# A change to a kernel

A Trainium2 kernel in raw Bass. Each change is traced through the code before it is run; then its result is given, and at the end why.

## The inputs

From the reference program:

~~~python
D_MODEL = 1024
BATCH = 1
SEQ = 512
DEPTH = 2
N_MIXERS = 2
RWKV_HEAD_SIZE = 64
RWKV_HEADS = D_MODEL // RWKV_HEAD_SIZE
DECAY_LORA = 64
AAA_LORA = 64
GATE_LORA = 160
GN_EPS = 64e-5
N_SHIFT_BRANCHES = 6
POOL_WINDOWS = (2, 4, 8, 16)
POOL_GROUPS = 4
POOL_GROUP_WIDTH = D_MODEL // POOL_GROUPS
PEER_HEADS = 8
N_KEYS = 128
N_EXPERTS = N_KEYS * N_KEYS
PEER_TOPK = 16
PEER_DK = 256
PEER_DK_HALF = PEER_DK // 2
PEER_BLOCK = 128
ALPHA = (2 * DEPTH) ** 0.25
BETA = (8 * DEPTH) ** -0.25
LN_EPS = 1e-5
N_MOD = 6
kernel_name = 'hybrid_rwkv7_pool_peer_deepnorm_adaln'
_drawn_inputs = setup_inputs
def setup_inputs(seed: int = 0) -> dict:
    key = jax.random.key(seed)
    ks = list(jax.random.split(key, 32))
    D = D_MODEL
    n_rwkv = (DEPTH + 1) // 2
    n_pool = DEPTH // 2
    H, N = RWKV_HEADS, RWKV_HEAD_SIZE
    return {
        'x': _normal(ks[0], (BATCH, SEQ, D), 1.0),
        'c': _normal(ks[1], (BATCH, D), 1.0),
        'ada_w': _normal(ks[2], (DEPTH, D, N_MOD * D), D ** -0.5),
        'ada_b': _normal(ks[3], (DEPTH, N_MOD * D), 0.02),
        'ln_g': 1.0 + _normal(ks[4], (DEPTH, 2, D), 0.05),
        'ln_b': _normal(ks[5], (DEPTH, 2, D), 0.02),
        'rw_mu': jax.random.uniform(ks[6], (n_rwkv, N_SHIFT_BRANCHES, D), jnp.float32),
        'rw_w_rkv': _normal(ks[7], (n_rwkv, 3, D, D), D ** -0.5),
        'rw_w0': jax.random.uniform(ks[8], (n_rwkv, D), jnp.float32, -6.0, -1.0),
        'rw_w1': _normal(ks[9], (n_rwkv, D, DECAY_LORA), 0.5 * D ** -0.5),
        'rw_w2': _normal(ks[10], (n_rwkv, DECAY_LORA, D), 0.5 * DECAY_LORA ** -0.5),
        'rw_a0': _normal(ks[11], (n_rwkv, D), 0.1),
        'rw_a1': _normal(ks[12], (n_rwkv, D, AAA_LORA), D ** -0.5),
        'rw_a2': _normal(ks[13], (n_rwkv, AAA_LORA, D), AAA_LORA ** -0.5),
        'rw_g1': _normal(ks[14], (n_rwkv, D, GATE_LORA), D ** -0.5),
        'rw_g2': _normal(ks[15], (n_rwkv, GATE_LORA, D), GATE_LORA ** -0.5),
        'rw_k_k': 0.85 + _normal(ks[16], (n_rwkv, D), 0.05),
        'rw_k_a': 1.0 + _normal(ks[17], (n_rwkv, D), 0.05),
        'rw_r_k': _normal(ks[18], (n_rwkv, H, N), 0.1),
        'rw_lnx_g': 1.0 + _normal(ks[19], (n_rwkv, D), 0.05),
        'rw_lnx_b': _normal(ks[20], (n_rwkv, D), 0.02),
        'rw_w_o': _normal(ks[21], (n_rwkv, D, D), BETA * D ** -0.5),
        'pl_w_in': _normal(ks[22], (n_pool, D, D), D ** -0.5),
        'pl_w_grp': _normal(ks[23], (n_pool, POOL_GROUPS, POOL_GROUP_WIDTH, POOL_GROUP_WIDTH), POOL_GROUP_WIDTH ** -0.5),
        'pl_scale': 1.0 + _normal(ks[24], (n_pool, D), 0.1),
        'pl_w_out': _normal(ks[25], (n_pool, D, D), BETA * D ** -0.5),
        'pe_w_q': _normal(ks[26], (DEPTH, D, PEER_HEADS * PEER_DK), D ** -0.5),
        'pe_keys': _normal(ks[27], (DEPTH, PEER_HEADS, 2, N_KEYS, PEER_DK_HALF), PEER_DK_HALF ** -0.5),
        'pe_u': _normal(ks[28], (DEPTH, N_EXPERTS, D), D ** -0.5),
        'pe_v': _normal(ks[29], (DEPTH, N_EXPERTS, D), BETA),
    }
def setup_inputs(seed=0):
    import zlib
    import numpy as np
    out = dict(_drawn_inputs(seed))
    spreads = {}
    factors = {'rw_w1': 2.95, 'rw_w2': 3.056, 'rw_a0': 3.197, 'rw_lnx_g': 3.126, 'rw_lnx_b': 4.54}
    for name, (base, spread) in spreads.items():
        noise = np.random.default_rng([zlib.crc32(name.encode()), seed]).standard_normal(out[name].shape)
        drawn = base * np.exp(spread * noise) if base else spread * noise
        out[name] = __import__('jax').numpy.asarray(drawn.astype(out[name].dtype))
    for name, factor in factors.items():
        out[name] = (out[name] * factor).astype(out[name].dtype)
    return out
~~~

## The kernel

This version passes the check below. Parts that the changes do not touch are left out, as marked.

~~~python
from contextlib import ExitStack
import concourse.bass as bass
from concourse import mybir
F32 = mybir.dt.float32
F32R = mybir.dt.float32r
U32 = mybir.dt.uint32
ALU = mybir.AluOpType
ACT = mybir.ActivationFunctionType
AX = mybir.AxisListType
P = 128
HEAD = 64
TOPK = 16
POOL_WINDOWS = (2, 4, 8, 16)
DEPTH = 2
# ... lines 15 to 17 left out
N_MOD = 6
LOG_DECAY = -float(2.718281828459045 ** -0.5)
LOWEST = -3.0e38
class Chain:
    def __init__(self, eng, sem, per=0):
        self.eng, self.sem, self.per, self.base, self.n, self.turn = eng, sem, per, 0, 0, None
# ... lines 24 to 26 left out
    def send(self, ins):
        ins.then_inc(self.sem, 1)
        self.n += 1
# ... lines 30 to 34 left out
    def enter(self, turn, first=0):
# ... lines 36 to 39 left out
def hold(eng, spare):
    eng.sem_inc(spare, 1)
def signals(nc, ctx, prefix):
    made = []
    def sem(name):
        made.append(nc.alloc_semaphore(prefix + name))
        return made[-1]
    def end():
        nc.clear_and_free_semaphores(made)
# ... lines 49 to 54 left out
    def __call__(self, name, shape, dtype=F32):
# ... lines 56 to 64 left out
FIRST_MODS = 2
BESIDE_PRODUCTS = DEPTH * N_MOD - FIRST_MODS
AT_COND, AT_BIAS = 88, 96
COLS = AT_BIAS + DEPTH * N_MOD * 8
SCAN_LEVELS = 5
HALF_P = P // 2
def scan_views(held):
    at, views = 0, {}
# ... lines 73 to 77 left out
def turn_x(pe, const, x_sb, banks, x_loaded, x_turned, h_made):
    TT, KT = x_sb.shape[1], x_sb.shape[2] // P
    for k in range(KT):
        if k >= 2:
            pe.wait_ge(h_made, k - 1)
        for t in range(TT):
            if k == 0 and x_loaded is not None:
                pe.wait_ge(x_loaded[t], 16)
            mm = pe.transpose(banks[k % 2][:, t * P:(t + 1) * P], x_sb[:, t, k * P:(k + 1) * P], const["ident"][:])
        mm.then_inc(x_turned, 1)
def modulate(nc, dve, const, layer, which, banks, hT, at, x_turned, h_made):
    KT, S = hT.shape[1], 512
    for k in range(KT):
        dve.wait_ge(x_turned, k + 1)
        col = (layer * N_MOD + which) * KT + k
        shift, scale = const["modT"][:, col:col + 1], const["modT"][:, col + KT:col + KT + 1]
        nc.vector.tensor_scalar(hT[:, k, at:at + S], banks[k % 2][:, 0:S], scale, shift, ALU.mult,
                                ALU.add).then_inc(h_made, 1)
def phase_rwkv_products(nc, const, arena, rw, xT, p, cols_in, const_in, heads_in, scan_in, ada, mod_rows):
    with ExitStack() as ctx:
        sem = signals(nc, ctx, "rwp_")
        KT, S = xT.shape[1], xT.shape[2]
        D = KT * P
        TT = S // P
        HALF = D // 2
        DL, AL, GL = p["w1"].shape[1], p["a1"].shape[1], p["g1"].shape[1]
        GR = GL - P
        NH = D // HEAD
        modT, ones = const["modT"], const["ones"]
        cols = const["cols"]
# ... lines 108 to 189 stand in the diff
            sp.wait_ge(held_loaded, 16)
            sp.wait_ge(rows_stored, 16)
# ... lines 192 to 198 stand in the diff
                pool.dma_start(mod_w[:, n % NM], ada[FIRST_MODS + n // KT, n % KT]).then_inc(mod_loaded[n % NM], 16)
        @block.vector
        def _(dve):
            v = nc.vector
            ch = Chain(dve, sem("dve"))
            v.memset(tw[DL:DL + 1, :], 1.0).then_inc(row_made, 1)
            v.memset(hT[:, :, 0:1], 0.0).then_inc(pad_made, 1)
# ... lines 206 to 241 stand in the diff
                if k == 0:
                    if n >= 2 * KT:
                        dve.wait_ge(mod_summed, n // KT - 1)
                    v.tensor_scalar(acc, mod_w[:, n % NM], cond[:, 0:1], None, ALU.mult).then_inc(mod_used, 1)
                else:
# ... lines 247 to 273 stand in the diff
            ch(v.tensor_copy(modT[:, two:], raw[:, two:]))
            for layer in range(DEPTH):
                for n in (1, 4):
                    m = layer * N_MOD + n
                    if m >= FIRST_MODS:
                        of_m = modT[:, m * KT:(m + 1) * KT]
                        ch(v.tensor_scalar(of_m, of_m, 1.0, None, ALU.add))
            dve.wait_ge(raw_turned, 1)
# ... lines 282 to 294 stand in the diff
                for k in range(KT):
# ... lines 296 to 364 stand in the diff
                take(R0 + m, rw["rT"][:, m], ACT.Copy)
            for m in range(KT):
# ... lines 367 to 394 stand in the diff
    with ExitStack() as ctx:
        sem = signals(nc, ctx, "scan_")
        KT, TT = D // P, S // P
        NH = D // HEAD
        RH = NH // 2
        RT = RH * HEAD // P
        STREAMS, SH = 2, RH // 2
        RD = RH * HEAD
        H = HALF_P
        ROUNDS = 2 * TT
        CENTRE = -LOG_DECAY * P / 2
        LV = SCAN_LEVELS
        cols, ident = const["cols"], const["ident"]
        c_kk, c_ka, c_rk = cols[:, 64:72], cols[:, 72:80], cols[:, 80:88]
        held = scan_views(rw["held"])
        masks, pairs = held["masks"], held["pairs"]
        levels = held["levels"].rearrange("p (n q) -> p n q", q=H)
        n16, to_heads = rw["n16"], held["spread"][0:NH].rearrange("h (m q) -> h m q", q=P)
        half_of = [slice(0, H), slice(H, P)]
        other = [slice(H, P), slice(0, H)]
        AR = arena("AR", [P, KT, 2, P])
        BT, KS = arena("BT", [P, KT, P]), arena("KS", [P, KT, P])
# ... lines 417 to 452 left out
        yc_made, sq_made, var_made, dev_made = sem("yc"), sem("sq"), sem("var"), sem("dev")
        rstd_made, y_finished = sem("rstd"), sem("y_finished")
        wo_loaded = [sem(f"wo{k}_loaded") for k in range(KT)]
# ... lines 456 to 464 left out
        def finish_y(eng, ch, K):
# ... lines 466 to 472 left out
            eng.tensor_tensor(rw["g"][:, c, rd], rw["g"][:, c, rd], yc[:], ALU.mult).then_inc(y_finished, 1)
        @block.sync
        def _(sp):
# ... lines 476 to 480 left out
            for k in range(KT):
                sp.dma_start(w_o["raw"][:, k], w_out[k * P:(k + 1) * P, :]).then_inc(wo_loaded[k], 16)
        @block.gpsimd
        def _(pool):
            g = nc.gpsimd
            ch = Chain(pool, sem("pool"))
            def prepare_keys(K):
# ... lines 488 to 492 left out
                    ins = g.tensor_scalar(t0[:, m], rw["kT"][:, n, c * P:(c + 1) * P], c_kk[:, n:n + 1], None, ALU.mult)
# ... lines 494 to 498 left out
                    ins = g.tensor_scalar(factor[:, m], rw["aT"][:, n, c * P:(c + 1) * P], c_ka[:, n:n + 1], omka[:, n:n + 1],
                                          ALU.mult, ALU.add)
                ins.then_inc(factor_made, 1)
                pool.wait_ge(factor_made, 2 * K + 1)
                g.tensor_tensor(factor[:], factor[:], chunk("kT", K), ALU.mult).then_inc(factor_made, 1)
# ... lines 504 to 520 left out
            for k in range(SPLIT_EARLY):
                pool.wait_ge(wo_rounded, k + 1)
                g.tensor_tensor(w_o["lo"][:, k], w_o["raw"][:, k], w_o["hi"][:, k].bitcast(F32), ALU.subtract).then_inc(wo_split, 1)
        @block.vector
        def _(dve):
# ... lines 526 to 542 left out
                ch(v.tensor_tensor(t1[:], t0[:], chunk("aT", K), ALU.mult))
# ... lines 544 to 558 left out
            def take_pairs(K, s):
                mine = slice(SH * s, SH * s + SH)
                dve.wait_ge(m4_made, RH * K + SH * (s + 1))
                for h in range(2):
                    part = half_of[h]
                    ins = v.tensor_tensor(pm[part, mine], m4[part, K % 2, mine, part],
# ... lines 565 to 577 left out
            def take_variance(K):
                dve.wait_ge(sq_made, K + 1)
                ch(v.tensor_reduce(st2[:], heads(ysq[:]), AX.X, ALU.add))
                v.tensor_scalar(st2[:], st2[:], 1.0 / HEAD, GN_EPS, ALU.mult, ALU.add).then_inc(var_made, 1)
            def invert_deviation(K):
                dve.wait_ge(dev_made, K + 1)
                v.reciprocal(st2[:], st2[:]).then_inc(rstd_made, 1)
            def add_state(K):
# ... lines 586 to 588 left out
                for h in range(2):
                    part = half_of[h]
# ... lines 591 to 630 left out
        def _(act):
# ... lines 632 to 705 left out
        def _(pe):
# ... lines 707 to 721 left out
            def sum_bonus(K):
# ... lines 723 to 726 left out
                for m in range(RT):
                    for h in range(2):
                        part = half_of[h]
                        mm = pe.matmul(bonB[part, 2 * m:2 * m + 2], rkp[:, m, part], rk_sum[:, RT * r + m], start=True, stop=True,
                                       skip_group_check=True)
# ... lines 732 to 740 left out
            def begin(K, s):
                pe.wait_ge(m4_made, RH * K + SH * (s + 1))
                for b in range(2):
                    pe.matmul(XY[s][:, b, 0:SH * H], identR[:], eyeR[:].rearrange("p i q -> p (i q)"), start=True, stop=False,
                              skip_group_check=True)
                pe.wait_ge(pm_made, STREAMS * K + (s + 1))
                for i in range(SH):
                    j = SH * s + i
                    for h in range(2):
                        part = half_of[h]
                        pe.matmul(tB[s][part, 0, i], pm[part, j], ident[part, part], start=False, stop=True, skip_group_check=True)
                    for h in range(2):
                        part = half_of[h]
                        mm = pe.matmul(tB[s][other[h], 1, i], ident[part, part], pm[part, j], start=False, stop=True,
                                       skip_group_check=True)
                mm.then_inc(d_done, 1)
            def level(K, n):
                before = STREAMS * LV * K + STREAMS * n
                for s in range(STREAMS):
                    pe.wait_ge(d_taken, before + (s + 1))
                    for i in range(SH):
                        j = SH * s + i
                        for h in range(2):
                            part = half_of[h]
                            mm = pe.matmul(zb[s][other[h], i], m4[part, K % 2, j, part], tt[part, 0, j], start=True, stop=True,
                                           skip_group_check=True)
                    mm.then_inc(z_done, 1)
                for s in range(STREAMS):
                    pe.wait_ge(zs_made, before + (s + 1))
                    for i in range(SH):
                        j = SH * s + i
                        for h in range(2):
                            pe.matmul(tB[s][half_of[h], 0, i], tt[other[h], 1, j], zs[other[h], j], start=False, stop=True,
                                      skip_group_check=True)
# ... lines 775 to 912 left out
def load_norm_rows(sp, kept, layer, which, mod_rows, ln_g, ln_b, loaded):
    D = ln_g.shape[0]
# ... lines 915 to 923 left out
    v, D = nc.vector, nt["square"].shape[1]
# ... lines 925 to 928 left out
    ch(v.scalar_tensor_tensor(out=t, in0=x, scalar=ALPHA, in1=t, op0=ALU.mult, op1=ALU.add, accum_out=total))
    v.tensor_scalar(nt["mean"][:, i:i + 1], total, -1.0 / D, None, ALU.mult).then_inc(nt["mean_made"], 1)
def norm_dev(nc, act, nt, i, t):
    a, D = nc.scalar, nt["square"].shape[1]
# ... lines 933 to 943 left out
    ch(v.scalar_tensor_tensor(out=t, in0=t, scalar=mean, in1=g_row[:], op0=ALU.add, op1=ALU.mult))
    v.scalar_tensor_tensor(out=x, in0=t, scalar=dev, in1=b_row[:], op0=ALU.mult, op1=ALU.add).then_inc(nt["normed"], 1)
SPLIT_EARLY = 5
def phase_mixer_out(nc, const, arena, kept, y_rows, w, x, load_norm):
    with ExitStack() as ctx:
        sem = signals(nc, ctx, "out0_")
        xt, gate, g_row, b_row = kept["x"], kept["gate"], kept["g_row"], kept["b_row"]
        TT, D = xt.shape[1], xt.shape[2]
        KT, S = D // P, TT * P
        nt = norm_tiles(arena, sem, D, TT)
        yhi, ylo = arena("yhi", [P, KT, S], F32R), arena("ylo", [P, KT, S], F32R)
        ps = ctx.enter_context(nc.psum_tensor("out0_ps", [P, 6, 512], F32))
        tb, yb = [ps[:, b] for b in (4, 5)], [ps[:, 0:2], ps[:, 2:4]]
        of_tile = [b.rearrange("p a q -> p (a q)") for b in yb]
        rows_loaded, x_loaded = sem("rows_loaded"), sem("x_loaded")
# ... lines 959 to 1021 left out
def phase_pool_mixer(nc, const, arena, base, kept, w_in, load_norm, p):
    with ExitStack() as ctx:
        sem = signals(nc, ctx, "pool_")
        xt, gate, g_row, b_row = kept["x"], kept["gate"], kept["g_row"], kept["b_row"]
        TT, D = xt.shape[1], xt.shape[2]
        KT, S = D // P, TT * P
        GROUPS = len(POOL_WINDOWS)
        TPG = KT // GROUPS
        PAD = 16
        FIRST = 4
        arena = Arena(nc, "pool", w_in["end"], arena.end)
# ... lines 1033 to 1037 left out
        hT, lo = arena("hT", [P, KT, S]), Arena(nc, "poolhlo", h_at, arena.end)("lo", [P, KT, S], F32R)
# ... lines 1039 to 1044 left out
        ps = ctx.enter_context(nc.psum_tensor("pool_ps", [P, 8, 512], F32))
        ring, xb, cb = [ps[:, b] for b in range(KT)], [ps[:, 4], ps[:, 5]], ps[:, 6]
# ... lines 1047 to 1049 left out
        w_loaded = [sem(f"w{k}_loaded") for k in range(KT)]
        scale_turned, scale_made, counted = sem("scale_turned"), sem("scale"), sem("counted")
        x_turned, h_made, hi_made, lo_made = sem("x_turned"), sem("h_made"), sem("hi"), sem("lo")
        product_done, z_made, p_made = sem("product"), sem("z_made"), sem("p_made")
# ... lines 1054 to 1161 left out
            def make_h(k):
                dve.wait_ge(x_turned, k + 1)
                col = N_MOD * KT + k
                shift, by = const["modT"][:, col:col + 1], const["modT"][:, col + KT:col + KT + 1]
                v.tensor_scalar(hT[:, k], xb[k % 2], by, shift, ALU.mult, ALU.add).then_inc(h_made, 1)
# ... lines 1167 to 1219 left out
NU, NH, NL = 6, 3, 4
# ... lines 1221 to 1229 left out
def phase_peer(nc, const, arena, kept, pe_t, name, layer, w_q, keysT, uT, u_rows, v_tab, v_rows, mod_rows, w_dram, gelu_dram,
               load_norm, dst, w_next=None):
    with ExitStack() as ctx:
        sem = signals(nc, ctx, name + "_")
        x_sb = kept["x"]
        TT, D = x_sb.shape[1], x_sb.shape[2]
        KT, S = D // P, TT * P
# ... lines 1237 to 1242 left out
        GROUPS = P // G
# ... lines 1244 to 1248 left out
        HALF, HALF_TILES, PIECES = GROUPS // 2, BLOCK_TILES // 2, 4
# ... lines 1250 to 1286 left out
        hT, wq = early("hT", [P, KT, S]), early("wq", [P, 2, KT, 2 * P])
# ... lines 1288 to 1291 left out
        sc, rest = early("sc", [P, 2, TT, P]), kept["g_row"][:].rearrange("p (s t k) -> p s t k", t=TT, k=P)
# ... lines 1293 to 1312 left out
        acc = ctx.enter_context(nc.psum_tensor(f"{name}_acc", [P, TT, D], F32))
# ... lines 1314 to 1320 left out
        w_loaded = [sem("w0_loaded"), sem("w1_loaded")]
# ... lines 1322 to 1342 left out
        with nc.Block() as block:
# ... lines 1344 to 1515 left out
            def _(act):
# ... lines 1517 to 1551 left out
                def take_v(q, turns, e):
                    act.wait_ge(v_loaded[q % NU], 16 * (TURN // NU) * turns + 16 * (q // NU) + 16)
                    if q >= NH:
                        act.wait_ge(out_done, e - (NH - 1))
                    a.activation(vhi[:, q % NH], vr[:, q % NU], ACT.Copy).then_inc(vhi_made, 1)
# ... lines 1557 to 1612 left out
            def _(pool):
# ... lines 1614 to 1633 left out
                def low_query(n, half):
                    ks = slice(half * KT // 2, (half + 1) * KT // 2)
                    pool.wait_ge(whi_made, 2 * (n - 1) + (half + 1))
                    g.tensor_tensor(wlo[:, n % 2, ks].rearrange("p k e -> p (k e)"), wq[:, n % 2, ks].rearrange("p k e -> p (k e)"),
                                    whi[:, n % 2, ks].bitcast(F32).rearrange("p k e -> p (k e)"), ALU.subtract).then_inc(wlo_made, 1)
                for k in range(KT):
                    pool.wait_ge(hhi_made, k + 1)
                    g.tensor_tensor(hlo[:, k], hT[:, k], hhi[:, k].bitcast(F32), ALU.subtract).then_inc(hlo_made, 1)
# ... lines 1642 to 1657 left out
                for e in range(ET):
                    q = e % NU
                    pool.wait_ge(vhi_made, e + 1)
                    g.tensor_tensor(vlo[:, q], vr[:, q], vhi[:, e % NH].bitcast(F32), ALU.subtract).then_inc(vlo_made, 1)
# ... lines 1662 to 1670 left out
            def _(dve):
# ... lines 1672 to 1681 left out
                def add_row(s):
# ... lines 1683 to 1687 left out
                    v.scalar_tensor_tensor(out=acc_g, in0=row[:, s % NG], scalar=p_g[:, s:s + 1], in1=acc_g, op0=ALU.mult,
                                           op1=ALU.add).then_inc(acc_made, 1)
# ... lines 1690 to 1706 left out
                for n in range(HEADS):
# ... lines 1708 to 1715 left out
                    first = val[:, 0].unsqueeze(3).to_broadcast([P, TT, TOPK, TOPK])
# ... lines 1717 to 1735 left out
                    v.tensor_scalar(idx[:, col], idx_f[:], float(layer * ET * P), None, ALU.add).then_inc(idx_made, 1)
                v.sem_inc(all_less, 1)
# ... lines 1738 to 1765 left out
                def weigh(e):
                    dve.wait_ge(gl_loaded[e % NU], 16 * (e // NU + 1))
                    dve.wait_ge(wt_loaded[e % NU // 2], 16 * (e // NU + 1))
                    if e >= NH:
                        dve.wait_ge(plo_made, e - NH + 1)
                    parts = lambda x: x.rearrange("p (b t) -> p b t", t=P // 2)
                    v.tensor_tensor(parts(pf[e % NH]), parts(gl[:, e % NU]), wt[:, e % NU // 2, :, e % 2], ALU.mult).then_inc(pf_made, 1)
                def low_p(e):
                    dve.wait_ge(phi_made, e + 1)
                    v.tensor_tensor(plo[:, e % NH], pf[e % NH], phi[:, e % NH].bitcast(F32), ALU.subtract).then_inc(plo_made, 1)
# ... lines 1776 to 1803 left out
def hybrid_trunk(nc, x, xT, ada, ln_g, ln_b, cols_in, const_in, heads_in, scan_in, rw_w_rkv, rw_w0, rw_w1, rw_w2, rw_a1, rw_a2,
# ... lines 1805 to 1807 left out
    S, D = x.shape
    KT, TT = D // P, S // P
# ... lines 1810 to 1815 left out
    made = fixed("made", [P, 3 * P])
    const = dict(made=made, ident=made[:, 0:P], ones=made[:, P:2 * P], iota=made[:, 2 * P:3 * P],
                 cols=fixed("cols", [P, COLS]), cond=fixed("cond", [P, KT]),
# ... lines 1819 to 1823 left out
    rw = {n: rwa(n, [P, KT, S]) for n in ("rT", "kT", "aT")}
    rw.update({n: rwa(n, [P, TT, D]) for n in ("s", "v", "g")})
    rw.update(n16=rwa("n16", [D // HEAD, S]), held=rwa("held", [P, 2304]))
    pr = dict(w0=rw_w0[0], w_rkv=rw_w_rkv[0], w1=rw_w1[0], w2=rw_w2[0], a1=rw_a1[0],
              a2=rw_a2[0], g1=rw_g1[0], g2=rw_g2[0], lnx_g=rw_lnx_g[0], lnx_b=rw_lnx_b[0])
# ... lines 1829 to 1840 left out
    def peer(layer, dst, w_next=None):
# ... lines 1842 to 1848 left out
_INS = ["x", "xT", "ada", "ln_g", "ln_b", "cols", "const", "heads", "scan", "rw_w_rkv", "rw_w0", "rw_w1", "rw_w2", "rw_a1", "rw_a2",
        "rw_g1", "rw_g2", "rw_lnx_g", "rw_lnx_b", "rw_w_o", "pl_w_in", "pl_w_grp", "pl_scale", "pl_w_out",
        "pe_wqP", "pe_keysT", "pe_uT", "pe_u", "pe_v"]
def constants(np):
    p, q = np.arange(P)[:, None], np.arange(P)[None, :]
    half, j = p % HALF_P, np.arange(HALF_P)[None, :]
    one = lambda x: np.broadcast_to(x, np.broadcast_shapes(x.shape, (P, 1))).astype(np.float32)
    heads = np.concatenate([one(np.arange(16)[None, :] == 2 * m + p // HEAD) for m in range(8)], 1)
    made = np.concatenate([one(p == q), np.ones((P, P), np.float32), np.broadcast_to(q, (P, P)).astype(np.float32)], 1)
    masks = np.concatenate([one(q > p), one(q >= p), one(q > p), one(q >= p)], 1)
    sums = np.concatenate([one(q >= p), one(q > p)], 1)
    levels = []
    for n in range(1, SCAN_LEVELS + 1):
        block = 1 << n
        levels.append(one((half // (2 * block) == j // (2 * block)) & (half % (2 * block) >= block) & (j % (2 * block) < block)))
    spread_ = np.concatenate([one((p < 16) & (p == 2 * m + q // HEAD)) for m in range(8)], 1)
    scan = np.concatenate([masks, sums, one(half == j), one((half % 2 == 0) & (j == half + 1))] + levels + [spread_], 1)
    return made, heads, scan
def laid_out(np, inputs):
    made = dict(inputs)
    of = lambda n: np.asarray(inputs[n])
    columns = lambda a: a.reshape(-1, P).T
# ... lines 1871 to 1876 stand in the diff
    L, D, _ = w_q.shape
    H = keys.shape[1]
    made["pe_wqP"] = w_q.reshape(L, D // P, P, H, 2 * P).transpose(0, 3, 2, 1, 4)
    made["pe_keysT"] = keys.reshape(L, 2 * H, P, P).transpose(0, 3, 1, 2)
    made["pe_u"], made["pe_v"] = u.reshape(-1, D), of("pe_v").reshape(-1, D)
    made["pe_uT"] = u.reshape(L, -1, P, D // P, P).transpose(0, 1, 4, 3, 2)
    return made
def kernel(**inputs):
    import numpy as np
    import concourse.bacc as bacc
    from concourse.bass_utils import run_bass_kernel_spmd
    nc = bacc.Bacc("TRN2", target_bir_lowering=False, num_devices=1)
    arrays, args = {}, []
    inputs = laid_out(np, inputs)
    for name in _INS:
        a = np.ascontiguousarray(inputs[name])
        arrays[f"in_{name}"] = a
        args.append(nc.dram_tensor(f"in_{name}", a.shape, mybir.dt.from_np(a.dtype), kind="ExternalInput").ap())
    args.append(nc.dram_tensor("out", arrays["in_x"].shape, F32, kind="ExternalOutput").ap())
    hybrid_trunk(nc, *args)
    r = run_bass_kernel_spmd(nc, [arrays], core_ids=[0])
    return r.results[0]["out"]
~~~

## The check

Each version is built for the chip and then run in the instruction-level simulator with its race detector on. The run must end, and the outputs must be finite and agree with the reference within bounds. A version can fail by a data race, a semaphore race, a deadlock, NaN or inf, wrong values, a read of memory that it has not written, or a refusal by the build. The simulator fills memory that was never written with NaN and refuses most reads of bytes that still belong to an earlier tile.

## Change 1, to the kernel above

~~~diff
--- before.py
+++ after.py
@@ -108,82 +108,97 @@
         cond, biasT, raw = const["cond"], cols[:, AT_BIAS:COLS], const["mod_raw"]
         hT = arena("hT", [P, KT, S + 1])
         xs = arena("xs", [P, 2, KT, S])
-        w = arena("w", [P, 2, KT, HALF])
+        OWN, MORE = KT, TT
+        w_own = arena("w", [P, OWN, D])
+        w = [w_own[:, n] for n in range(OWN)] + [rw["s"][:, n] for n in range(MORE)]
         tw, ta, tg = arena("tw", [DL + 1, S]), arena("ta", [AL, S]), arena("tg", [P, 2, S])
         sq, sig, mu1 = arena("sq", [P, 2, S]), arena("sig", [P, KT]), arena("mu1", [P, 48])
-        mod_acc, to_sum = arena("mod_acc", [P, D]), arena("to_sum", [P, KT, NH])
+        mod_acc, to_sum, bias1 = arena("mod_acc", [P, D]), arena("to_sum", [P, KT, NH]), arena("bias1", [P, 2 * KT])
         held = rw["held"]
         w1 = held[:, 0:KT * DL].rearrange("p (k e) -> p k e", e=DL)
         a1 = held[:, KT * DL:KT * (DL + AL)].rearrange("p (k e) -> p k e", e=AL)
         g1 = held[:, KT * (DL + AL):KT * (DL + AL + GL)].rearrange("p (k e) -> p k e", e=GL)
-        NF = 2 * KT * S // D
-        first_w = xs[:].rearrange("p a k s -> p (a k s)").rearrange("p (n d) -> p n d", d=D)
-        first_acc = w[:, 1].rearrange("p k s -> p (k s)").rearrange("p (n d) -> p n d", d=D)
+        NF = 4
+        first_w = [rw[n][:].rearrange("p k s -> p (k s)")[:, 2 * D * b:2 * D * b + 2 * D].rearrange("p (m k q) -> p m k q", m=2, q=P)
+                   for n in ("kT", "aT") for b in range(2)]
+        first_acc = [sq[:, b, 0:2 * P].rearrange("p (m q) -> p m q", q=P) for b in range(2)]
         mod_w = rw["g"]
         NM = mod_w.shape[1]
         mod_sum = [mod_acc[:], rw["aT"][:].rearrange("p k s -> p (k s)")[:, 0:D]]
         raw_rows = sq[0:modT.shape[1], 0, 0:P]
-        low = w[:, 0].rearrange("p k s -> p (k s)")
-        w2, a2, g2a, g2b = (low[0:DL + 1, 0:D], low[0:AL, D:2 * D], low[:, 2 * D:3 * D], low[0:GR, 3 * D:4 * D])
-        banks = [ctx.enter_context(nc.psum_tensor(f"rwp_ps{i}", [P, 512], F32)) for i in range(7)]
-        ring, mod_bank, norm_bank = banks[0:4], banks[4], banks[5]
-        first_sums = banks[6]
+        w2, a2, g2a, g2b = w[0][0:DL + 1, :], w[1][0:AL, :], w[2], w[3][0:GR, :]
+        RING = 6
+        ps = ctx.enter_context(nc.psum_tensor("rwp_ps", [P, 8, 512], F32))
+        ring, mod_bank, norm_bank = [ps[:, b] for b in range(RING)], ps[:, 6], ps[:, 7]
+        first_sums = [b[:, 0:2 * KT].rearrange("p (m k) -> p m k", k=KT) for b in (mod_bank, norm_bank)]
         cols_loaded, const_loaded, held_loaded = sem("cols_loaded"), sem("const_loaded"), sem("held_loaded")
         x_loaded = [sem(f"x{k}_loaded") for k in range(KT)]
         sig_made, cond_made, mu1_made = sem("sig"), sem("cond"), sem("mu1")
         first_loaded = [sem(f"first{n}_loaded") for n in range(NF)]
-        first_used, first_made, first_summed, mods_made = sem("first_used"), sem("first_made"), sem("first_summed"), sem("mods")
+        first_step, first_summed = sem("first_step"), sem("first_summed")
+        raw_taken, shifts_made = sem("raw_taken"), sem("shifts")
         mod_loaded = [sem(f"mod{n}_loaded") for n in range(NM)]
         mod_used, mod_summed, raw_made = sem("mod_used"), sem("mod_summed"), sem("raw_made")
         raw_turned, rows_made, rows_stored = sem("raw_turned"), sem("rows_made"), sem("rows_stored")
         h_made, pad_made, row_made = sem("h_made"), sem("pad_made"), sem("row_made")
-        w_loaded, lora_loaded = [sem("w0_loaded"), sem("w1_loaded")], sem("lora_loaded")
+        w_loaded, lora_loaded, low_loaded = [sem(f"w{n}_loaded") for n in range(OWN + MORE)], sem("lora_loaded"), sem("low_loaded")
         part_made, xs_made, product_done, evacuated = sem("part_made"), sem("xs_made"), sem("product_done"), sem("evacuated")
         sq_made, norm_step, norm_max, norm_root = sem("sq"), sem("norm_step"), sem("norm_max"), sem("norm_root")
         R0, K0, V0 = 0, KT, 2 * KT
-        TW = V0 + 2 * TT
-        S0 = TW + 1
-        TA = S0 + 2 * TT
-        A0 = TA + 1
-        TG = A0 + KT
-        G0 = TG + 2
-        END = G0 + 2 * TT
-        last_use = [K0, V0, TW, S0, A0, G0]
-        sums_before = {5: 0, K0 + 1: 1, K0 + 3: 2, K0 + 6: 3, V0: 4, V0 + 2: 5, V0 + 4: 6, V0 + 6: 7, TW: 8, TA: 9}
-        assert len(sums_before) == BESIDE_PRODUCTS
-        mods_after = {1: 3, 2: 3, 3: 4}
+        TW = V0 + RING
+        V6 = TW + 1
+        S0 = V6 + KT - RING
+        TG = S0 + 2 * TT
+        TA = TG + 2
+        GA = TA + 1
+        A0 = GA + TT
+        GB = A0 + KT
+        END = GB + TT
+        xs_order = (0, 1, 2, 3, 5, 4)
+        slot_of = {0: 0, 1: 1, 2: 0, 3: 1, 5: 1, 4: 0}
+        free_after = {2: K0, 3: V0, 5: TW + 1, 4: S0}
+        mods_after = {1: 2, 2: 4, 3: 2, 4: 2}
         assert sum(mods_after.values()) == BESIDE_PRODUCTS
+        def w_at(n, k):
+            at = KT * n + k
+            return at % (OWN + MORE), 16 * (at // (OWN + MORE) + 1)
         block = ctx.enter_context(nc.Block())
         @block.sync
         def _(sp):
-            def load_first(n):
-                if n >= NF:
-                    sp.wait_ge(first_used, n - NF + 1)
-                sp.dma_start(first_w[:, n % NF], ada[n // KT, n % KT]).then_inc(first_loaded[n % NF], 16)
+            def load_first(k):
+                if k >= NF:
+                    sp.wait_ge(first_step, KT * (k - NF + 1))
+                for m in range(2):
+                    sp.dma_start(first_w[k % NF][:, m].rearrange("p k q -> p (k q)"), ada[m, k]).then_inc(first_loaded[k % NF], 16)
+            def load_w(n, k):
+                slot, _ = w_at(n, k)
+                sp.dma_start(w[slot], p["w_rkv"][n][k * P:(k + 1) * P, :]).then_inc(w_loaded[slot], 16)
             sp.dma_start(cols[:], cols_in).then_inc(cols_loaded, 16)
-            for n in range(NF):
-                load_first(n)
+            load_first(0)
             sp.dma_start(const["made"][:], const_in).then_inc(const_loaded, 16)
+            for k in range(KT):
+                if k + 1 < KT:
+                    load_first(k + 1)
+                sp.dma_start(hT[:, k, 1:S + 1], xT[:, k]).then_inc(x_loaded[k], 16)
+                load_w(0, k)
+            for k in range(MORE):
+                load_w(1, k)
             sp.dma_start(to_sum[:].rearrange("p m h -> p (m h)"), heads_in).then_inc(const_loaded, 16)
-            for k in range(KT):
-                sp.dma_start(hT[:, k, 1:S + 1], xT[:, k]).then_inc(x_loaded[k], 16)
-            for n in range(NF, FIRST_MODS * KT):
-                load_first(n)
-            src = [p["w_rkv"][n // 2].rearrange("(k p) e -> p k e", p=P)[:, :, (n % 2) * HALF:(n % 2 + 1) * HALF] for n in range(6)]
-            sp.dma_start(w[:, 0], src[0]).then_inc(w_loaded[0], 16)
-            sp.wait_ge(first_summed, 1)
-            sp.dma_start(w[:, 1], src[1]).then_inc(w_loaded[1], 16)
             for t, name in ((w1, "w1"), (a1, "a1"), (g1, "g1")):
                 sp.dma_start(t, p[name].rearrange("(k p) e -> p k e", p=P)).then_inc(lora_loaded, 16)
-            for n in range(2, 6):
-                sp.wait_ge(product_done, (n - 1) * 4)
-                sp.dma_start(w[:, n % 2], src[n]).then_inc(w_loaded[n % 2], 16)
-            sp.wait_ge(product_done, 5 * 4)
-            sp.dma_start(w2[0:DL], p["w2"]).then_inc(w_loaded[0], 16)
-            sp.dma_start(w2[DL:DL + 1], p["w0"].rearrange("(a d) -> a d", a=1)).then_inc(w_loaded[0], 16)
+            sp.wait_ge(product_done, K0)
+            for k in range(MORE, KT):
+                load_w(1, k)
+            for k in range(KT - MORE):
+                load_w(2, k)
+            sp.wait_ge(product_done, V0)
+            for k in range(KT - MORE, KT):
+                load_w(2, k)
+            sp.dma_start(w2[0:DL], p["w2"]).then_inc(low_loaded, 16)
+            sp.dma_start(w2[DL:DL + 1], p["w0"].rearrange("(a d) -> a d", a=1)).then_inc(low_loaded, 16)
             for dst, s in ((a2, p["a2"]), (g2a, p["g2"][0:P, :]), (g2b, p["g2"][P:GL, :])):
-                sp.dma_start(dst, s).then_inc(w_loaded[0], 16)
-            sp.wait_ge(product_done, G0)
+                sp.dma_start(dst, s).then_inc(low_loaded, 16)
+            sp.wait_ge(product_done, TA + 1)
             sp.dma_start(held[:, 0:scan_in.shape[1]], scan_in).then_inc(held_loaded, 16)
             sp.wait_ge(rows_made, 1)
             sp.dma_start(mod_rows.rearrange("(m p) -> m p", p=P), raw_rows).then_inc(rows_stored, 16)
@@ -192,7 +207,7 @@
             sp.wait_ge(const_loaded, 32)
         @block.gpsimd
         def _(pool):
-            pool.wait_ge(first_used, NF)
+            pool.wait_ge(first_step, KT * 6)
             for n in range(BESIDE_PRODUCTS * KT):
                 if n >= NM:
                     pool.wait_ge(mod_used, n - NM + 1)
@@ -206,36 +221,43 @@
             dve.wait_ge(sig_made, 1)
             v.tensor_tensor(cond[:], cols[:, AT_COND:AT_BIAS], sig[:], ALU.mult).then_inc(cond_made, 1)
             v.tensor_scalar(mu1[:], cols[:, 0:48], -1.0, 1.0, ALU.mult, ALU.add).then_inc(mu1_made, 1)
+            ch.send(v.tensor_copy(bias1[:, 0:KT], biasT[:, 0:KT]))
+            ch(v.tensor_scalar(bias1[:, KT:2 * KT], biasT[:, KT:2 * KT], 1.0, None, ALU.add))
             dve.wait_ge(cond_made, 1)
-            for n in range(FIRST_MODS * KT):
-                m, k = n // KT, n % KT
-                dve.wait_ge(first_loaded[n % NF], 16 * (n // NF + 1))
-                if k == 0:
-                    ch(v.tensor_scalar(first_acc[:, m], first_w[:, n % NF], cond[:, 0:1], None, ALU.mult))
-                    v.sem_inc(first_used, 1)
-                else:
-                    v.scalar_tensor_tensor(out=first_acc[:, m], in0=first_w[:, n % NF], scalar=cond[:, k:k + 1],
-                                           in1=first_acc[:, m], op0=ALU.mult, op1=ALU.add).then_inc(first_used, 1)
-                    dve.wait_ge(first_used, n + 1)
-            dve.wait_ge(first_summed, 1)
-            two = FIRST_MODS * KT
-            ch(v.tensor_copy(raw[:, 0:two], first_sums[:, 0:two]))
-            ch(v.tensor_tensor(modT[:, 0:two], raw[:, 0:two], biasT[:, 0:two], ALU.add))
-            ch(v.tensor_scalar(modT[:, KT:two], modT[:, KT:two], 1.0, None, ALU.add))
             dve.wait_ge(pad_made, 1)
             dve.wait_ge(mu1_made, 1)
+            bias_of = bias1[:].rearrange("p (m k) -> p m k", k=KT)
+            shift_of, raw_of = (t[:, 0:2 * KT].rearrange("p (m k) -> p m k", k=KT) for t in (modT, raw))
+            def sum_first(k):
+                acc = first_acc[k % 2]
+                dve.wait_ge(first_loaded[k % NF], 32 * (k // NF + 1))
+                if k >= 2:
+                    dve.wait_ge(first_summed, k - 1)
+                for i in range(KT):
+                    part = first_w[k % NF][:, :, i]
+                    if i == 0:
+                        v.tensor_scalar(acc, part, cond[:, 0:1], None, ALU.mult).then_inc(first_step, 1)
+                    else:
+                        dve.wait_ge(first_step, KT * k + i)
+                        v.scalar_tensor_tensor(out=acc, in0=part, scalar=cond[:, i:i + 1], in1=acc, op0=ALU.mult,
+                                               op1=ALU.add).then_inc(first_step, 1)
             def make_h(k):
+                dve.wait_ge(first_summed, k + 1)
+                v.tensor_copy(raw_of[:, :, k:k + 1], first_sums[k % 2][:, :, k:k + 1]).then_inc(raw_taken, 1)
+                dve.wait_ge(raw_taken, k + 1)
+                v.tensor_tensor(shift_of[:, :, k:k + 1], raw_of[:, :, k:k + 1], bias_of[:, :, k:k + 1], ALU.add).then_inc(shifts_made, 1)
+                dve.wait_ge(shifts_made, k + 1)
                 dve.wait_ge(x_loaded[k], 16)
                 v.tensor_scalar(hT[:, k, 1:S + 1], hT[:, k, 1:S + 1], modT[:, KT + k:KT + k + 1], modT[:, k:k + 1], ALU.mult,
                                 ALU.add).then_inc(h_made, 1)
-            def shift_part(n, k):
+            def shift_part(i, n, k):
                 dve.wait_ge(h_made, k + 1)
-                v.tensor_scalar(xs[:, n % 2, k], hT[:, k, 0:S], cols[:, n * KT + k:n * KT + k + 1], None,
+                v.tensor_scalar(xs[:, slot_of[n], k], hT[:, k, 0:S], cols[:, n * KT + k:n * KT + k + 1], None,
                                 ALU.mult).then_inc(part_made, 1)
-            def own_part(n, k):
-                dve.wait_ge(part_made, n * KT + k + 1)
-                v.scalar_tensor_tensor(out=xs[:, n % 2, k], in0=hT[:, k, 1:S + 1], scalar=mu1[:, n * KT + k:n * KT + k + 1],
-                                       in1=xs[:, n % 2, k], op0=ALU.mult, op1=ALU.add).then_inc(xs_made, 1)
+            def own_part(i, n, k):
+                dve.wait_ge(part_made, i * KT + k + 1)
+                v.scalar_tensor_tensor(out=xs[:, slot_of[n], k], in0=hT[:, k, 1:S + 1], scalar=mu1[:, n * KT + k:n * KT + k + 1],
+                                       in1=xs[:, slot_of[n], k], op0=ALU.mult, op1=ALU.add).then_inc(xs_made, 1)
             def add_mod(n):
                 k, acc = n % KT, mod_sum[n // KT % 2]
                 dve.wait_ge(mod_loaded[n % NM], 16 * (n // NM + 1))
@@ -247,27 +269,35 @@
                     dve.wait_ge(mod_used, n)
                     v.scalar_tensor_tensor(out=acc, in0=mod_w[:, n % NM], scalar=cond[:, k:k + 1], in1=acc, op0=ALU.mult,
                                            op1=ALU.add).then_inc(mod_used, 1)
+            sum_first(0)
+            for k in range(KT):
+                if k + 1 < KT:
+                    sum_first(k + 1)
+                make_h(k)
+                shift_part(0, 0, k)
+                own_part(0, 0, k)
+            dve.wait_ge(first_step, KT * KT)
             mods = 0
-            for n in range(6):
-                if n >= 2:
-                    dve.wait_ge(product_done, last_use[n - 2])
-                for k in range(KT + 2):
-                    if n == 0 and k < KT:
-                        make_h(k)
-                    if 0 < k < KT + 1:
-                        shift_part(n, k - 1)
-                    if k >= 2:
-                        own_part(n, k - 2)
+            for i, n in enumerate(xs_order):
+                if n in free_after:
+                    dve.wait_ge(product_done, free_after[n])
+                if i > 0:
+                    for k in range(KT + 1):
+                        if k < KT:
+                            shift_part(i, n, k)
+                        if k >= 1:
+                            own_part(i, n, k - 1)
+                if n == 3:
+                    n16 = rw["n16"]
+                    dve.wait_ge(norm_step, KT)
+                    v.tensor_scalar(n16[:], norm_bank[0:NH, :], 1e-24, None, ALU.max).then_inc(norm_max, 1)
                 for _ in range(mods_after.get(n, 0) * KT):
                     add_mod(mods)
                     mods += 1
-                if n == 4:
-                    n16 = rw["n16"]
-                    dve.wait_ge(norm_step, KT)
-                    v.tensor_scalar(n16[:], norm_bank[0:NH, :], 1e-24, None, ALU.max).then_inc(norm_max, 1)
-                    dve.wait_ge(norm_root, 1)
-                    ch(v.reciprocal(n16[:], n16[:]))
+            dve.wait_ge(norm_root, 1)
+            ch(v.reciprocal(n16[:], n16[:]))
             dve.wait_ge(mod_summed, BESIDE_PRODUCTS)
+            two = FIRST_MODS * KT
             ch(v.tensor_copy(raw[:, two:], mod_bank[:, 0:BESIDE_PRODUCTS * KT]))
             v.tensor_tensor(raw[:], raw[:], biasT, ALU.add).then_inc(raw_made, 1)
             dve.wait_ge(raw_made, 1)
@@ -282,13 +312,6 @@
             v.tensor_copy(raw_rows, mod_bank[0:modT.shape[1], 0:P]).then_inc(rows_made, 1)
         @block.tensor
         def _(pe):
-            pe.wait_ge(const_loaded, 32)
-            pe.wait_ge(first_used, FIRST_MODS * KT)
-            for m in range(FIRST_MODS):
-                for k in range(KT):
-                    mm = pe.matmul(first_sums[:, m * KT + k:m * KT + k + 1], first_acc[:, m, k * P:(k + 1) * P], ones[:, 0:1],
-                                   start=True, stop=True)
-            mm.then_inc(first_summed, 1)
             count = [0]
             def sum_mod(n):
                 pe.wait_ge(mod_used, KT * (n + 1))
@@ -296,69 +319,123 @@
                     mm = pe.matmul(mod_bank[:, n * KT + k:n * KT + k + 1], mod_sum[n % 2][:, k * P:(k + 1) * P], ones[:, 0:1],
                                    start=True, stop=True)
                 mm.then_inc(mod_summed, 1)
+            def sum_first(k):
+                pe.wait_ge(first_step, KT * (k + 1))
+                if k >= 2:
+                    pe.wait_ge(raw_taken, k - 1)
+                for m in range(2):
+                    mm = pe.matmul(first_sums[k % 2][:, m, k:k + 1], first_acc[k % 2][:, m], ones[:, 0:1], start=True, stop=True)
+                mm.then_inc(first_summed, 1)
+            def room(n):
+                if n >= RING:
+                    pe.wait_ge(evacuated, n - RING + 1)
+                return ring[n % RING]
             def product(width, terms):
                 n = count[0]
-                if n in sums_before:
-                    sum_mod(sums_before[n])
-                if n >= len(ring):
-                    pe.wait_ge(evacuated, n - len(ring) + 1)
-                out = ring[n % len(ring)][0:width, :]
+                out = room(n)[0:width, :]
                 for j, (lhsT, rhs) in enumerate(terms):
-                    if n == 0:
-                        pe.wait_ge(xs_made, j + 1)
                     mm = pe.matmul(out, lhsT, rhs, start=(j == 0), stop=(j == len(terms) - 1))
                 mm.then_inc(product_done, 1)
                 count[0] += 1
+            def term(n, k, m):
+                at, _ = w_at(n, k)
+                x = xs[:, slot_of[n], k]
+                if n < 2:
+                    return w[at][:, m * P:(m + 1) * P], x
+                half, t = divmod(m, TT)
+                return x[:, t * P:(t + 1) * P], w[at][:, half * HALF:(half + 1) * HALF]
+            def step(n, k):
+                at, loaded = w_at(n, k)
+                pe.wait_ge(w_loaded[at], loaded)
+                pe.wait_ge(xs_made, KT * n + k + 1)
+                for m in range(RING):
+                    out = room(KT * n + m) if k == 0 else ring[(KT * n + m) % RING]
+                    mm = pe.matmul(out, *term(n, k, m), start=(k == 0), stop=(k == KT - 1), skip_group_check=True)
+                    if k == KT - 1:
+                        mm.then_inc(product_done, 1)
+                        count[0] += 1
+            def rest(n, m):
+                product(P, [term(n, k, m) for k in range(KT)])
             def sum_squares(m):
                 pe.wait_ge(sq_made, m + 1)
                 pe.matmul(norm_bank[0:NH, :], to_sum[:, m], sq[:, m % 2], start=(m == 0),
                           stop=(m == KT - 1)).then_inc(norm_step, 1)
-            for n in range(2):
-                if n == 1:
-                    pe.wait_ge(xs_made, 2 * KT)
-                for m in range(KT):
-                    h = 2 * n + m // 4
-                    pe.wait_ge(w_loaded[h % 2], 16 * (h // 2 + 1))
-                    product(P, [(w[:, h % 2, k, (m % 4) * P:(m % 4 + 1) * P], xs[:, n % 2, k]) for k in range(KT)])
-                    if n == 1 and m >= 2:
-                        sum_squares(m - 2)
-            pe.wait_ge(xs_made, 3 * KT)
-            for half in range(2):
-                pe.wait_ge(w_loaded[half], 16 * 3)
-                for t in range(TT):
-                    product(P, [(xs[:, 0, k, t * P:(t + 1) * P], w[:, half, k]) for k in range(KT)])
-                    if half == 0 and t < 2:
-                        sum_squares(KT - 2 + t)
+            pe.wait_ge(const_loaded, 16)
+            sum_first(0)
+            for k in range(KT):
+                if k + 1 < KT:
+                    sum_first(k + 1)
+                step(0, k)
+            rest(0, 6)
+            rest(0, 7)
+            sums_in = {(1, 3): 0, (1, 6): 1, (2, 1): 3, (2, 4): 4, (2, 6): 5}
+            for k in range(KT):
+                if (1, k) in sums_in:
+                    sum_mod(sums_in[1, k])
+                step(1, k)
+            pe.wait_ge(const_loaded, 32)
+            sum_squares(0)
+            sum_squares(1)
+            rest(1, 6)
+            sum_squares(2)
+            sum_squares(3)
+            sum_mod(2)
+            rest(1, 7)
+            sum_squares(4)
+            sum_squares(5)
+            for k in range(KT):
+                if (2, k) in sums_in:
+                    sum_mod(sums_in[2, k])
+                step(2, k)
+                if k == 0:
+                    sum_squares(6)
+                    sum_squares(7)
             pe.wait_ge(lora_loaded, 48)
             pe.wait_ge(xs_made, 4 * KT)
-            product(DL, [(w1[:, k], xs[:, 1, k]) for k in range(KT)])
-            pe.wait_ge(w_loaded[0], 16 * 8)
+            product(DL, [(w1[:, k], xs[:, slot_of[3], k]) for k in range(KT)])
+            rest(2, 6)
+            sum_mod(6)
+            rest(2, 7)
+            assert count[0] == S0
+            pe.wait_ge(low_loaded, 16 * 5)
             pe.wait_ge(row_made, 1)
             pe.wait_ge(evacuated, TW + 1)
             for half in range(2):
                 for t in range(TT):
                     product(P, [(tw[:, t * P:(t + 1) * P], w2[:, half * HALF:(half + 1) * HALF])])
+            sum_mod(7)
             pe.wait_ge(xs_made, 5 * KT)
-            product(AL, [(a1[:, k], xs[:, 0, k]) for k in range(KT)])
+            product(P, [(g1[:, k, 0:P], xs[:, slot_of[5], k]) for k in range(KT)])
+            product(GR, [(g1[:, k, P:GL], xs[:, slot_of[5], k]) for k in range(KT)])
+            pe.wait_ge(xs_made, 6 * KT)
+            product(AL, [(a1[:, k], xs[:, slot_of[4], k]) for k in range(KT)])
+            def gates(half):
+                for t in range(TT):
+                    cs = slice(half * HALF, (half + 1) * HALF)
+                    product(P, [(tg[:, 0, t * P:(t + 1) * P], g2a[:, cs]), (tg[0:GR, 1, t * P:(t + 1) * P], g2b[:, cs])])
+            pe.wait_ge(evacuated, TG + 2)
+            sum_mod(8)
+            gates(0)
+            sum_mod(9)
             pe.wait_ge(evacuated, TA + 1)
             for m in range(KT):
                 product(P, [(a2[:, m * P:(m + 1) * P], ta[:])])
-            pe.wait_ge(xs_made, 6 * KT)
-            product(P, [(g1[:, k, 0:P], xs[:, 1, k]) for k in range(KT)])
-            product(GR, [(g1[:, k, P:GL], xs[:, 1, k]) for k in range(KT)])
+            gates(1)
+            assert count[0] == END
             pe.wait_ge(raw_made, 1)
             pe.transpose(mod_bank[0:modT.shape[1], 0:P], raw[:], const["ident"][:]).then_inc(raw_turned, 1)
-            pe.wait_ge(evacuated, TG + 2)
-            for half in range(2):
-                for t in range(TT):
-                    cs = slice(half * HALF, (half + 1) * HALF)
-                    product(P, [(tg[:, 0, t * P:(t + 1) * P], g2a[:, cs]), (tg[0:GR, 1, t * P:(t + 1) * P], g2b[:, cs])])
-            assert count[0] == END
         @block.scalar
         def _(act):
             def take(n, out, func, width=P, bias=0.0):
                 act.wait_ge(product_done, n + 1)
-                nc.scalar.activation(out, ring[n % len(ring)][0:width, :], func, bias=bias).then_inc(evacuated, 1)
+                nc.scalar.activation(out, ring[n % RING][0:width, :], func, bias=bias).then_inc(evacuated, 1)
+            def take_v(j):
+                half, t = divmod(j, TT)
+                n = V0 + j if j < RING else V6 + j - RING
+                take(n, rw["v"][:, t, half * HALF:(half + 1) * HALF], ACT.Copy)
+            def take_gates(half):
+                for t in range(TT):
+                    take((GA, GB)[half] + t, rw["g"][:, t, half * HALF:(half + 1) * HALF], ACT.Copy)
             act.wait_ge(cols_loaded, 16)
             nc.scalar.activation(sig[:], cols[:, AT_COND:AT_BIAS], ACT.Sigmoid).then_inc(sig_made, 1)
             for m in range(KT):
@@ -367,28 +444,28 @@
                 act.wait_ge(product_done, K0 + m + 1)
                 if m >= 2:
                     act.wait_ge(norm_step, m - 1)
-                nc.scalar.activation(sq[:, m % 2], ring[(K0 + m) % len(ring)][:], ACT.Square,
+                nc.scalar.activation(sq[:, m % 2], ring[(K0 + m) % RING], ACT.Square,
                                      scale=cols[:, 64 + m:65 + m]).then_inc(sq_made, 1)
                 take(K0 + m, rw["kT"][:, m], ACT.Copy)
-            for half in range(2):
-                for t in range(TT):
-                    take(V0 + half * TT + t, rw["v"][:, t, half * HALF:(half + 1) * HALF], ACT.Copy)
+            for j in range(RING):
+                take_v(j)
+            take(TW, tw[0:DL], ACT.Tanh, DL)
+            for j in range(RING, KT):
+                take_v(j)
             act.wait_ge(norm_max, 1)
             nc.scalar.activation(rw["n16"][:], rw["n16"][:], ACT.Sqrt).then_inc(norm_root, 1)
-            take(TW, tw[0:DL], ACT.Tanh, DL)
             for half in range(2):
                 for t in range(TT):
                     take(S0 + half * TT + t, rw["s"][:, t, half * HALF:(half + 1) * HALF], ACT.Sigmoid)
+            take(TG, tg[:, 0], ACT.Sigmoid)
+            take(TG + 1, tg[0:GR, 1], ACT.Sigmoid, GR)
             take(TA, ta[:], ACT.Copy, AL)
+            act.wait_ge(mod_used, BESIDE_PRODUCTS * KT)
+            take_gates(0)
             act.wait_ge(mod_summed, BESIDE_PRODUCTS)
             for m in range(KT):
                 take(A0 + m, rw["aT"][:, m], ACT.Sigmoid, bias=cols[:, 56 + m:57 + m])
-            take(TG, tg[:, 0], ACT.Sigmoid)
-            take(TG + 1, tg[0:GR, 1], ACT.Sigmoid, GR)
-            act.wait_ge(mod_used, BESIDE_PRODUCTS * KT)
-            for half in range(2):
-                for t in range(TT):
-                    take(G0 + half * TT + t, rw["g"][:, t, half * HALF:(half + 1) * HALF], ACT.Copy)
+            take_gates(1)
 def spread(cols, n):
     return cols.unsqueeze(2).to_broadcast([P, cols.shape[1], n])
 def phase_rwkv_scan(nc, const, arena, rw, p, D, S, w_o, w_out):
@@ -1871,6 +1948,8 @@
     x, ada = of("x")[0], of("ada_w")
     made["xT"] = x.T.reshape(-1, P, x.shape[0]).transpose(1, 0, 2)
     made["ada"] = ada.reshape(DEPTH, -1, P, N_MOD, x.shape[1]).transpose(0, 3, 1, 2, 4).reshape(DEPTH * N_MOD, -1, P, x.shape[1])
+    first = made["ada"][:FIRST_MODS].reshape(FIRST_MODS, -1, P, x.shape[1] // P, P).transpose(0, 3, 2, 1, 4)
+    made["ada"] = np.concatenate([first.reshape(made["ada"][:FIRST_MODS].shape), made["ada"][FIRST_MODS:]])
     made["cols"] = np.concatenate([columns(of(n)) for n in ("rw_mu", "rw_w0", "rw_a0", "rw_k_k", "rw_k_a", "rw_r_k", "c", "ada_b")], 1)
     made["const"], made["heads"], made["scan"] = constants(np)
     w_q, keys, u = (np.asarray(inputs[n]) for n in ("pe_w_q", "pe_keys", "pe_u"))
~~~

### Trace

1. The hunks, in order.
- Setup: `w` becomes 12 slots (8 of the arena's `w`, 4 of `rw["s"]`). `first_w` moves into `rw["kT"]`/`rw["aT"]`, and `first_acc` into `sq`. `bias1` is new. PSUM becomes `ps` with 8 banks (ring 0-5, `mod_bank` 6, `norm_bank` 7). Semaphores and product numbers change.
- SP: load order and waits. GpSimd: waits `first_step` 48.
- DVE: per-column `sum_first` and `make_h`, `slot_of`, mods reordered.
- PE: `sum_first`, k-outer `step`, `rest`, new order. ACT: matching takes.
- `laid_out`: the first two mods of `ada` are re-laid.

2. Product numbers. KT=8, TT=4, RING=6 give K0=8, V0=16, TW=22, V6=23, S0=25, TG=33, TA=35, GA=36, A0=40, GB=48, END=52. PE issues 8, 8, 6, 1 (TW), 2 = 25, so `assert count[0] == S0` holds. Then 8 decay, 2 TG, 1 TA, 4 gates, 8 A0, 4 gates = 52. ACT takes in the same order: rT, kT, `take_v` 0-5, TW, `take_v` 6-7, S0, TG, TA, `take_gates(0)`, A0, `take_gates(1)`. Each bank is therefore read under its own number.

3. Layout of `ada`. The first two mods become (m, out block, p, in block, 128). `ada[m, k]` is then [P, 8*128], and `first_w[..][:, :, i]` is [P, 2, 128], the rows of input block i. It is multiplied by `cond[:, i:i+1]`, summed over i, and contracted over partitions with ones. That yields column k of shift and scale. `bias1` adds 1 to the scale half. The values match; `raw` keeps the unbiased sum, and biasT is added later as before.

4. First-mod buffers. 2*D*b plus 2048 floats fits in the 4096 of `kT` or `aT`. Reload k=4 waits `first_step` 8, meaning slot 0's eight steps are done; k=7 waits 32. The DVE waits `first_loaded` 32 or 64, the full total of both DMAs, and the second pair is issued only after the first was used. Does `first_acc[k%2]` get overwritten early? DVE waits `first_summed` k-1 and PE has finished k-2 by then. Closed.

5. Banks 6 and 7 in `sum_first`. PE k=2 waits `raw_taken` 1, so DVE's read of bank 6 is over before PE writes it again. DVE reads bank k%2 after `first_summed` k+1, while PE may write only the other bank. Both matmuls of a call use `start=True` on separate columns. The Trainium skill says a start clears written-bits over the bank and not data, and nothing accumulates here. `sum_mod(0)` rewrites bank 6 after `mod_used` 8, later than all `raw_taken` waits on the DVE. `sum_squares(0)` rewrites bank 7 after PE waited `xs_made` 8, also later than `make_h(7)`. Closed.

6. Is `pe.wait_ge(const_loaded, 16)` met by the wrong DMA? Both `made` and `to_sum` increment that semaphore, and DMAs on one queue need not complete in order. SP issues `to_sum` after `load_first(7)`, which waits `first_step` 32. Steps above 16 need the DVE's wait `first_summed` 1 in `sum_first(2)`, and PE gives that only after passing `const_loaded` 16. So the second DMA is issued after the wait has been met, and only `made` can meet it.

7. Weight slots. n=1, k=0..3 use slots 8-11 at 16; k=4..7 use slots 0-3 at 32; n=2 uses 4-7 and then 8-11 at 32. SP reloads 0-7 after `product_done` 8 (all n=0 products) and 8-11 after 16. `w2`, `a2`, `g2a`, `g2b` land in slots 0-3, also after 16, when the n=1 terms are done. Slots 8-11 lie in `rw["s"]`; ACT writes that from product 25, after `rest(2, 7)` as product 24. Closed.

8. Slots of `xs`. n=2 into slot 0 waits 8 (xs 0 used); n=3 into slot 1 waits 16; n=5 into slot 1 waits 23 (TW done); n=4 into slot 0 waits 25 (all V done). `xs_made` counts by position i; PE waits KT*n+k+1 for n=0..2, then 32 (n=3), 40 (n=5), 48 (n=4), which agree with `xs_order`.

9. K-outer groups. `step` keeps six groups open, but products 0-5, 8-13 and 16-21 each fall in six different banks, so no start clears another group's bits. Does `room` cover the `Square` reads? Product 21 uses bank 3, last holding product 15, and waits `evacuated` 16, which is given by the Copy after `Square`. The Trainium skill states ScalarE's queue is strict FIFO; the Square stands before that Copy, and a signal on the last instruction of an in-order run is also how `take_pairs` works. Low suspicion.

10. Deadlock at the start. SP at loop k=5 waits `first_step` 24: DVE needs `make_h(0)` (x 0 already issued) and PE's `sum_first(0)`, `sum_first(1)`. At k=6, 32 needs `make_h(1)` and x 1. PE's `step(0, 0)` needs w slot 0, issued. DVE's `sum_first(k+1)` needs `first_summed` k, and PE issues its `sum_first(k)` before `step(0, k)`. No cycle.

11. Deadlock in the middle. `sum_mod` order on PE is 0, 1, 2 (between the rests), 3, 4, 5, 6, 7, 8, 9. DVE mod j waits `mod_summed` j-1 for j>=2. Mods 0-1 follow xs 1; 2-5 follow xs 2, and xs 2 itself needs only product 8; 6-7 follow xs 3. `step(2, 0)` needs `evacuated` 16: ACT's m=7 waits `norm_step` 6, and sums 0-5 were issued earlier. Sums 6-7 come right after, so DVE's `norm_step` 8 is met before `sum_mod(6)`. No cycle.

12. Deadlock at the end. xs 5 needs product 23, xs 4 needs 25, both before PE waits 40 and 48. `sum_mod(7)` needs mods through 64 and `mod_summed` 6, already given. `gates(0)` as 36-39 needs `evacuated` up to 34. ACT's wait `mod_used` 80 depends on mod 9 and `mod_summed` 8, after `sum_mod(7)`. A0 needs `evacuated` 36, the take of TA, which stands before that wait. Closed.

13. Shared regions late. `mod_sum[1]` in `aT` is first written after `first_step` 64, and ACT writes `aT` after `mod_summed` 10. `rw["g"]` is written after `mod_used` 80. `sq` is rewritten by Square after product 9, past PE's last `sum_first`. `scan_in` overwrites w1, a1, g1 after product 36, and TW, TG, TA are 22, 33-35. `bias1` adds 64 bytes; where `rw` lies relative to the arena is in left-out lines.

14. Operands. `ps` takes all 8 banks and each output stays in one. GpSimd gains no PSUM access. The new DVE operands start at partition 0. `part` and `acc` are both [P, 2, 128].

15. Nothing found fails. The riskiest new access is the shared `const_loaded` at 16, closed by `sp.wait_ge(first_step, KT * (k - NF + 1))` ahead of the heads DMA. Next is `rw["s"]` as weight slots, closed by the S0 order on PE. The forecast is a pass, with residual doubt about left-out allocation lines.

Verdict before the run: it passes the check (chance of passing: 86 in 100).

### Result

The version passed the check. It also gave the right result on a Trainium2 chip.

## Why change 1 passed

A near version deadlocked:

~~~text
DeadlockException: Deadlock detected!
simulate(): machine quiescent with 46 timeline(s) still parked — deadlock:
  core 0 I-1441: parked on SemWait { wait: SyncWait { sync_type: semaphore, id: 152, ant_name: Some("rwp_evacuated"), wait_mode: sem_ge_imm, wait_value: Some(41), wait_reg: None }, receive_overhead_ns: 29 }
  core 0 I-145: parked on SemWait { wait: SyncWait { sync_type: semaphore, id: 130, ant_name: Some("rwp_rows_made"), wait_mode: sem_ge_imm, wait_value: Some(1), wait_reg: None }, receive_overhead_ns: 0 }
[cut]
~~~

From that version to this one:

~~~diff
--- before.py
+++ after.py
@@ -415,10 +415,10 @@
                     product(P, [(tg[:, 0, t * P:(t + 1) * P], g2a[:, cs]), (tg[0:GR, 1, t * P:(t + 1) * P], g2b[:, cs])])
             pe.wait_ge(evacuated, TG + 2)
+            sum_mod(8)
             gates(0)
-            sum_mod(8)
+            sum_mod(9)
             pe.wait_ge(evacuated, TA + 1)
             for m in range(KT):
                 product(P, [(a2[:, m * P:(m + 1) * P], ta[:])])
-            sum_mod(9)
             gates(1)
             assert count[0] == END
~~~

The order of `sum_mod(9)` and the A0 products on PE could most easily have broken. ACT puts `act.wait_ge(mod_summed, BESIDE_PRODUCTS)`, that is 10, before its A0 takes, because `mod_sum[1]` lies in `rw["aT"]`. With RING = 6, `room` makes product n wait for `evacuated` n - 5.

A0 starts at product 40, so product 46 waits for 41, the evacuation of product 40. That take stands behind `mod_summed` 10. The passing version has `sum_mod(9)` before the A0 loop, so the tenth sum needs no A0 evacuation.

In the near version `sum_mod(9)` stood after the loop. PE stopped at product 46, ACT had evacuated 0 to 39 and waited for the tenth sum, and that sum waited behind PE. The message's `rwp_evacuated` wait with value 41 fits this exactly; I-1441 is likely that PE wait. The park on `rwp_rows_made` is a later consequence.

Moving `sum_mod(8)` ahead of `gates(0)` does not look like the cure: products 36 to 39 need at most 34 through `room` and 35 through the explicit wait. That single move was not run. The rule comes from the code; the message confirms the value.

The trace in hindsight. The forecast was right, but the decisive ring wait was not tested. Step 12 is false twice. "A0 needs `evacuated` 36": 36 is only the explicit wait, and `room` raises it to 41 at product 46 and 42 at product 47, takes that stand behind ACT's `mod_summed` 10. "needs `evacuated` up to 34": `pe.wait_ge(evacuated, TG + 2)` asks for 35. The order that saves A0, `sum_mod(9)` before the loop, went unnamed; step 13 mentioned `mod_summed` 10 only as protection of `aT`.

Step 10 asks for one sum too many: `first_step` 24 does not need PE's `sum_first(1)`, because the DVE's `make_h(0)` and `sum_first(2)` both wait only for `first_summed` 1; its finding of no cycle still holds. Step 9 leaned on `take_pairs`, whose increment is on left-out lines. The pass and chip run settle the allocation doubt of step 13 for this build.

To carry over. When a change reorders products through a ring of PSUM banks, compute each product's `evacuated` wait to the last one, and check that whatever the evacuating engine waits on first is issued by PE before the product that needs that evacuation.
